# A change to a kernel

A Trainium2 kernel in raw Bass. Each change is traced through the code before it is run; then its result is given, and at the end why.

## The inputs

From the reference program:

~~~python
D_MODEL = 2048
BATCH = 1
SEQ = 256
DEPTH = 1
CHUNK = 64
MIX_WIDTH = D_MODEL
CONV_CH = MIX_WIDTH // 2
SSM_CH = MIX_WIDTH - CONV_CH
CONV_WIDTH = 31
SSM_GROUP_WIDTH = 16
SSM_GROUPS = SSM_CH // SSM_GROUP_WIDTH
SSM_STATE = 64
IN_COLS = 2 * CONV_CH + 2 * SSM_CH
N_GROUPS = 4
EXPERTS_PER_GROUP = 8
TOP_K = 2
D_EXPERT = 512
EPS = 1e-6
kernel_name = 'hymba_conformer_s5_hmoe_trunk'
~~~

The reference program's inputs, by name, type and shape:

~~~text
x: float32 [1, 256, 2048]
c: float32 [1, 2048]
w_ada: float32 [1, 2048, 12288]
b_ada: float32 [1, 12288]
norm1_g: float32 [1, 2048]
w_in: float32 [1, 2048, 4096]
conv_w: float32 [1, 31, 1024]
conv_b: float32 [1, 1024]
conv_ln_g: float32 [1, 1024]
conv_ln_b: float32 [1, 1024]
ssm_a_re: float32 [1, 64, 64]
ssm_a_im: float32 [1, 64, 64]
ssm_b_re: float32 [1, 64, 64, 16]
ssm_b_im: float32 [1, 64, 64, 16]
ssm_c_re: float32 [1, 64, 16, 64]
ssm_c_im: float32 [1, 64, 16, 64]
ssm_d: float32 [1, 1024]
ssm_log_dt: float32 [1, 64]
out_norm_conv_g: float32 [1, 1024]
out_norm_ssm_g: float32 [1, 1024]
w_out: float32 [1, 2048, 2048]
norm2_g: float32 [1, 2048]
router_group_w: float32 [1, 2048, 4]
router_group_b: float32 [1, 4]
router_expert_w: float32 [1, 4, 2048, 8]
router_expert_b: float32 [1, 4, 8]
exp_w_gate: float32 [1, 4, 8, 2048, 512]
exp_w_up: float32 [1, 4, 8, 2048, 512]
exp_w_down: float32 [1, 4, 8, 512, 2048]
final_norm_g: float32 [2048]
~~~

## The kernel

This version passes the check below. Parts that the changes do not touch are left out, as marked.

~~~python
import math
from contextlib import ExitStack
import concourse.bass as bass
from concourse import mybir
ALU = mybir.AluOpType
ACT = mybir.ActivationFunctionType
AX = mybir.AxisListType
F32 = mybir.dt.float32
I32 = mybir.dt.int32
U32 = mybir.dt.uint32
P = 128
D = 2048
T = 256
TT = T // P
KD = D // P
CH = 1024
CT_ = CH // P
TAPS = 31
PAD = TAPS - 1
G, HG, S = 64, 16, 64
PAIRS = G // 2
QUADS = PAIRS // 4
HALF = T // 2
NG, NE, F = 4, 8, 512
EXP = NG * NE
SLOTS = 64
BE = 4
NB = EXP // BE
JOBS = (T // SLOTS) * NB
N = 512
EPS = 1e-6
MAGIC = 1.5 * 2.0 ** 23
TWO_PI_DOWN = 6.283185
PI_DOWN = 3.1415925
# ... lines 35 to 37 left out
RING = 12
UNIT = 2048
A_UNITS, B_UNITS, C_UNITS, D_UNITS = 32, 96, 16, 48
B_ORDER = [8, 9, 10, 11, 0, 1, 2, 3, 4, 5, 6, 7]
def ring_use(n):
    if n < A_UNITS:
        return n % 8, n // 8
    r, s = divmod(n - A_UNITS, RING)
    s = B_ORDER[s]
    return s, r + (4 if s < 8 else 0)
D_BASE = A_UNITS + B_UNITS + C_UNITS
D_USES = [13 if s < 8 else 10 for s in range(RING)]
CHUNKS = [(2048, "u"), (1024, "gate"), (0, "value"), (1536, "gate"), (512, "value"), (2560, "u"),
          (3072, "out_gate"), (3584, "out_gate")]
FIRST_TILE = [0, 0, 0, 4, 4, 4, 0, 4]
U_CHUNKS, VALUE_CHUNKS = (0, 5), (2, 4)
ADA_PARTS = [2, 3, 4, 5]
DRIVE_AT = [4, 5, 7, 8, 24, 26, 28, 30]
READ_AT = [7, 8, 10, 11, 28, 30, 32, 34]
SUM_AT = [25, 27, 29]
SIDE_STEPS = 35
def side_jobs(g):
    return [("drive", q) for q in range(QUADS) if DRIVE_AT[q] == g] + \
        [("read", q) for q in range(QUADS) if READ_AT[q] == g] + \
        [("sum", n) for n in range(3) if SUM_AT[n] == g]
def tile_stored(q):
    return 2 * U_CHUNKS[q // 4] + (q % 4) // 2 + 1
def trunk(nc, a, out):
    ctx = ExitStack()
    with ctx:
        def sb(name, shape, dt=F32):
            return ctx.enter_context(nc.sbuf_tensor(name, shape, dt))
        def sem(name):
            return ctx.enter_context(nc.semaphore(name))
        ring = sb("ring", [P, RING, UNIT])
        KB = 256
        arena = sb("arena", [P, 122 * KB])
        def at(kb, words, parts=P):
            o = int(kb * KB)
            return arena[0:parts, o:o + words]
        hT = at(0, 16 * KB).rearrange("p (k t) -> p k t", k=KD)
        cosT = at(16, 16 * KB).rearrange("p (q t) -> p q t", q=PAIRS)
# ... lines 80 to 103 left out
        x1T = at(0, 16 * KB).rearrange("p (k t) -> p k t", k=KD)
        x1 = at(66, 16 * KB).rearrange("p (t d) -> p t d", t=TT)
        gate1 = at(82, 8 * KB)
        gtmp = at(90, 4 * KB).rearrange("p (b n) -> p b n", b=2)
        xT = at(16, 16 * KB).rearrange("p (k t) -> p k t", k=KD)
        acc = at(32, 16 * KB).rearrange("p (t d) -> p t d", t=TT)
        yexp = at(48, 8 * KB).rearrange("p (n c) -> p n c", n=4)
# ... lines 111 to 113 left out
        onehot = at(0, 2 * KB).rearrange("p (x s) -> p x s", x=TT * BE)
        pick = at(62, 2 * KB).rearrange("p (t s) -> p t s", t=TT)
        wpick = at(64, 2 * KB).rearrange("p (t s) -> p t s", t=TT)
        junk = at(2, 2 * KB)
# ... lines 118 to 125 left out
        g2 = sb("g2", [P, KD])
        mod = sb("mod", [P, 6, KD])
        bada = sb("bada", [P, 4, KD])
        own = sb("own", [P, 32])
# ... lines 130 to 147 left out
        def small(shape, dt_=F32, parts=P):
            words = math.prod(shape)
            v = arena[0:parts, place[0]:place[0] + words]
            place[0] += words
            if dt_ != F32:
                v = v.bitcast(dt_)
            if len(shape) == 2:
                v = v.rearrange("p (a b) -> p a b", a=shape[0])
            if len(shape) == 3:
                v = v.rearrange("p (a b c) -> p a b c", a=shape[0], b=shape[1])
            return v
        before = small([P])
        ones = small([P])
# ... lines 161 to 190 left out
        ps = ctx.enter_context(nc.psum_tensor("ps", [P, 8, N], F32))
        ab_dram = nc.dram_tensor("scale_shift_scratch", [2, D], F32, kind="Internal").ap()
        gate_dram = nc.dram_tensor("gate_scratch", [2, D], F32, kind="Internal").ap()
# ... lines 194 to 298 left out
        wpicks_ready = sem("weighted_picks_ready")
        gathered = sem("tokens_gathered")
        tok_even = sem("tokens_even_stored")
        tok_odd = sem("tokens_odd_stored")
        picks_turned = sem("picks_turned")
        scatter_ready = sem("scatter_ready")
# ... lines 305 to 325 left out
        def col(v):
            return v.rearrange("(p k) -> p k", k=KD)
        def b_unit(n):
            it, s = divmod(n, RING)
            u, kind = divmod(s, 3)
            if kind == 0:
                return ("in", it, u)
            m = it * 8 + 2 * u + kind - 1
            return ("ada", m // KD, m % KD)
        C_ORDER = [(n, q) for n in range(3) for q in (0, 1)] + [(n, q) for n in range(3) for q in (2, 3)] \
            + [(3, q) for q in range(4)]
        OUT_BANKS = [(0, 1), (4, 5), (2, 3), (0, 1)]
        block = ctx.enter_context(nc.Block())
        @block.sync
        def _(sp):
# ... lines 341 to 344 left out
            def start(n, s, dst, src):
                if s in last_user:
                    sp.wait_ge(consumed, last_user[s] + 1)
                last_user[s] = n
                sp.dma_start(dst, src).then_inc(landed[s], 16)
# ... lines 350 to 364 left out
            for m in range(C_UNITS):
# ... lines 366 to 368 left out
                if m == 8:
                    sp.wait_ge(side_done, QUADS)
                    sp.dma_start(x1, a["x"][0].rearrange("(t p) d -> p t d", p=P)).then_inc(x_again, 16)
                start(n, s, ring[:, s, :].rearrange("p (k n) -> p k n", k=4),
                      w_out[:, 4 * q:4 * q + 4, c * N:(c + 1) * N])
            def job_units(j, e0):
                m = 0
                for pr in range(2):
                    for stage in range(3):
                        for u in range(4):
                            for x in range(2):
                                s = m % RING
                                e = e0 + (2 * pr + x)
                                sp.wait_ge(consumed, j * D_UNITS + (D_BASE + m - RING + 1))
                                if stage < 2:
                                    w = (w_gate, w_up)[stage]
                                    src = w[bass.ds(e, 1), :, u * UNIT:(u + 1) * UNIT].rearrange("e p n -> (e p) n")
                                    dst = ring[:, s, :]
# ... lines 387 to 406 left out
        def _(pe):
            mm = nc.tensor.matmul
            def tr(dst, src, k):
                return nc.tensor.transpose(dst, src, ident[0:k, 0:k])
            def ada_unit(n, bank, k):
                s, u = ring_use(n)
                pe.wait_ge(landed[s], 16 * (u + 1))
                for j in range(4):
                    last = mm(ps[32 * j:32 * j + 32, bank, :], ccol[:, k:k + 1].to_broadcast([P, 32]), ring[:, s, j * N:(j + 1) * N],
                              start=(k == 0), stop=(k == KD - 1), skip_group_check=True)
                return last
            def turn_x(b):
                for k in (2 * b, 2 * b + 1):
                    for t in range(TT):
                        pe.wait_ge(x_normed, t + 1)
                        if b >= 4:
                            pe.wait_ge(x_stored, b - 3)
                        o = (k % 2) * T + t * P
                        last = tr(ps[:, 4 + b % 4, o:o + P], xr[:, t, k:D:KD], P)
                last.then_inc(x_turned, 1)
# ... lines 427 to 466 left out
            def channel_sum(n):
                pe.wait_ge(sum_consts, 1)
                pe.wait_ge(reduced, n + 1)
                if n < 3:
                    pe.wait_ge(side_stored, sum(g < SUM_AT[n] for g in READ_AT))
                    if n:
                        pe.wait_ge(sum_kept, n)
                else:
                    pe.wait_ge(drive_read, QUADS)
                mm(ps[:, 3 if n < 3 else 7, 0:T], mean_w, csum, start=True, stop=True).then_inc(sums, 1)
            def side(g):
                for job, q in side_jobs(g):
                    if job == "drive":
# ... lines 480 to 483 left out
                        for c in range(2):
                            for r in range(4):
                                last = mm(ps[:, 4 + r, c * T:(c + 1) * T], driveT[:, c, q, :], apart[:, r, :],
                                          start=True, stop=True)
                        last.then_inc(drive_done, 1)
                    elif job == "read":
# ... lines 490 to 495 left out
                        b = q % 2
                        mm(ps[:, 3, 0:T], skip[:, :], uT[:, q, :], start=True, stop=False, skip_group_check=True)
                        for c, w, x in ((0, 0, 0), (0, 1, 1), (1, 0, 1), (1, 1, 0)):
                            for r in range(4):
                                last = mm(ps[32 * r:32 * r + 32, 3, 0:T], readT[:, c, q, 32 * r:32 * r + 32],
                                          rot[:, b, w, r, x * T:(x + 1) * T], start=False,
                                          stop=(c == 1 and w == 1), skip_group_check=True)
                        last.then_inc(side_done, 1)
                    else:
                        channel_sum(q)
            for it in range(8):
                for u in range(4):
                    for kind in range(3):
                        n = A_UNITS + it * RING + 3 * u + kind
                        s, use = ring_use(n)
                        if kind == 0:
                            pe.wait_ge(landed[s], 16 * (use + 1))
                            for kk in range(4):
                                k = 4 * u + kk
                                if it == 0:
                                    pe.wait_ge(h_ready, k + 1)
                                for j in range(4):
                                    if k == 0 and it > 0 and j % 2 == 0:
                                        pe.wait_ge(chunk_stored, 2 * it - 1 + j // 2)
                                    last = mm(ps[:, j // 2, (j % 2) * T:(j % 2 + 1) * T],
                                              ring[:, s, kk * N + j * P:kk * N + (j + 1) * P], hT[:, k, :],
                                              start=(k == 0 and j % 2 == 0), stop=(k == KD - 1), skip_group_check=True)
                            last.then_inc(consumed, 1)
                            if u == 3:
# ... lines 525 to 537 left out
            def out_units(ms):
                for m in ms:
# ... lines 540 to 550 left out
                    if m == 6:
                        pe.wait_ge(ys_ready, CT_)
                    for kk in range(4):
                        for t in range(TT):
                            if m == 12 and kk == 0:
                                pe.wait_ge(x1_ready, t + 1)
                            first = q == 0 and kk == 0
                            end = q == 3 and kk == 3
                            last = mm(ps[:, OUT_BANKS[c][t], :], src[:, k0 + kk, t * P:(t + 1) * P],
                                      ring[:, s, kk * N:(kk + 1) * N], start=first, stop=end, skip_group_check=True)
                    last.then_inc(consumed, 1)
                    if q == 3:
                        pe.drain().then_inc(out_done, 1)
            def turn_x1(n):
                for t in range(TT):
                    pe.wait_ge(x1_ready, 2 * n + t + 1)
                    for h in range(2):
# ... lines 568 to 571 left out
                        for i in range(2):
                            k = 4 * n + 2 * h + i
                            last = tr(ps[:, 6 + h, i * T + t * P:i * T + (t + 1) * P], x1[:, t, k * P:(k + 1) * P], P)
                        if t == 1:
                            last.then_inc(x1_turned, 1)
            def logits(n):
                for k in range(4 * n, 4 * n + 4):
                    if k < 14:
                        pe.wait_ge(x1_kept, k // 2 + 1)
                    else:
                        pe.wait_ge(x1_last_kept, 1)
                    last = mm(ps[0:NG + EXP, 4, 0:T], wr[:, k, :], x1T[:, k, :], start=(k == 0), stop=(k == KD - 1),
                              skip_group_check=True)
                return last
            out_units([0])
            side(33)
            out_units([1])
            side(34)
            out_units([2, 3])
            channel_sum(3)
            out_units([4])
            pe.wait_ge(ab_landed, 16)
            tr(ps[:, 6, 0:2 * KD], ab_rows, 2 * KD).then_inc(ab_turned, 1)
            out_units(range(5, 10))
            turn_x1(0)
            out_units([10, 11])
            turn_x1(1)
            out_units([12, 13])
            turn_x1(2)
            pe.wait_ge(weights_ready, 1)
            pe.wait_ge(token_consts, 1)
            mm(ps[:, 5, 0:NG + EXP], ones, wrbs, start=True, stop=True).then_inc(lbias_done, 1)
            logits(0)
            logits(1)
            out_units([14, 15])
            logits(2)
            turn_x1(3)
            logits(3).then_inc(logits_done, 1)
            pe.wait_ge(logits_biased, 1)
            for t in range(TT):
                last = tr(ps[:, 1, t * 64:t * 64 + NG + EXP], lgT[:, t * P:(t + 1) * P], NG + EXP)
            last.then_inc(logits_turned, 1)
            pe.wait_ge(sel_ready, 1)
            mm(ps[:, 2, 0:EXP], before, sel[:, 0, 2, :], start=True, stop=True)
            mm(ps[:, 2, EXP:2 * EXP], before, sel[:, 1, 2, :], start=True, stop=False)
            mm(ps[:, 2, EXP:2 * EXP], ones, sel[:, 0, 2, :], start=False, stop=True).then_inc(rank_done, 1)
            mm(ps[:, 3, 0:EXP], ones, sel[:, 0, 2, :], start=True, stop=False)
            mm(ps[:, 3, 0:EXP], ones, sel[:, 1, 2, :], start=False, stop=True).then_inc(counts_done, 1)
            def job(j):
                def gather(pr, u):
                    for k in range(4 * u, 4 * u + 4):
                        if k >= 2:
                            pe.wait_ge((tok_even, tok_odd)[k % 2], j * 16 + 8 * pr + k // 2)
                        for t in range(TT):
                            last = mm(ps[:, 4 + k % 2, 0:P], x1[:, t, k:D:KD], pick[:, t, pr * P:(pr + 1) * P],
                                      start=(t == 0), stop=(t == 1))
                        last.then_inc(gathered, 1)
                pe.wait_ge(picks_ready, j + 1)
                m = 0
                for pr in range(2):
                    gather(pr, 0)
                    for stage in range(3):
                        if stage == 2:
                            pe.wait_ge(hidden_ready, j * 2 + pr + 1)
                            for i in range(4):
                                last = tr(ps[:, 4 + pr, i * P:(i + 1) * P], hid[:, i * P:(i + 1) * P], P)
                            last.then_inc(hidden_turned, 1)
                            pe.wait_ge(hidden_stored, j * 2 + pr + 1)
                        def combine(n):
                            pe.wait_ge(down_stored, j * 8 + pr * 4 + n + 1)
                            if n == 0 and pr == 0:
                                pe.wait_ge(scatter_ready, j + 1)
                            for t in range(TT):
                                if n or pr:
                                    pe.wait_ge(added, j * 16 + pr * 8 + 2 * n + t - 1)
                                mm(ps[:, 6 + t, :], wpickT[:, pr, t * P:(t + 1) * P], yexp[:, n, :],
                                   start=True, stop=True).then_inc(combined, 1)
                        for u in range(4):
                            if stage == 0:
                                if u == 1:
                                    gather(pr, 2)
                                if u == 2:
                                    gather(pr, 3)
                                if u == 3 and pr == 0:
                                    pe.wait_ge(wpicks_ready, j + 1)
                                    pe.wait_ge(added, j * 16)
                                    for p2 in range(2):
                                        for t in range(TT):
                                            last = tr(ps[:, 6 + p2, t * P:(t + 1) * P], wpick[:, t, p2 * P:(p2 + 1) * P], P)
                                    last.then_inc(picks_turned, 1)
                                pe.wait_ge(tok_even, j * 16 + 8 * pr + 2 * u + 2)
                                pe.wait_ge(tok_odd, j * 16 + 8 * pr + 2 * u + 2)
                            for x in range(2):
                                s = (m + x) % RING
                                pe.wait_ge(landed[s], j * 64 + 16 * (D_USES[s] + (m + x) // RING + 1))
                            for kk in range(4):
                                for x in range(2):
                                    s = (m + x) % RING
                                    half = slice(64 * x, 64 * x + 64)
                                    if stage < 2:
                                        k = 4 * u + kk
                                        slot = (2 * pr + x) * SLOTS
                                        last = mm(ps[half, stage, :], xT[:, k, slot:slot + SLOTS],
                                                  ring[:, s, kk * N:(kk + 1) * N], start=(k == 0),
                                                  stop=(k == KD - 1), skip_group_check=True)
                                    else:
                                        last = mm(ps[half, 2 + u % 2, :], hidT[:, kk, half],
                                                  ring[:, s, kk * N:(kk + 1) * N], start=(kk == 0),
                                                  stop=(kk == 3), skip_group_check=True)
                                    if kk == 3:
                                        last.then_inc(consumed, 1)
                            m += 2
                            if stage == 0 and u == 0:
                                gather(pr, 1)
                            if stage == 2:
                                pe.drain().then_inc(down_done, 1)
                                if u >= 1:
                                    combine(u - 1)
                        if stage < 2:
                            pe.drain().then_inc((gate_done, up_done)[stage], 1)
                        else:
                            combine(3)
            with pe.Fori(0, NB) as j:
                job(j)
            pe.wait_ge(jobs_ready, 1)
            n_jobs = pe.value_load(jobn[0:1, 0:1], min_val=NB, max_val=JOBS)
            with pe.If(n_jobs > NB):
                with pe.Fori(NB, n_jobs) as j:
                    job(j)
        @block.scalar
        def _(act):
            A = nc.scalar.activation
            for dst, src in (
                (ldt[:, :], a["ssm_log_dt"][0].rearrange("(r g) -> r g", g=2)),
                (prm[:, 0, :], a["ssm_a_re"][0].rearrange("(r g) s -> r (g s)", g=2)),
                (prm[:, 1, :], a["ssm_a_im"][0].rearrange("(r g) s -> r (g s)", g=2)),
                (bst[:, 0, :], a["ssm_b_re"][0].rearrange("(r g) s h -> r (g s h)", g=2)),
                (bst[:, 1, :], a["ssm_b_im"][0].rearrange("(r g) s h -> r (g s h)", g=2)),
                (cst[:, 0, :, :], a["ssm_c_re"][0].rearrange("(q g) h s -> (g h) q s", q=QUADS)),
                (cst[:, 1, :, :], a["ssm_c_im"][0].rearrange("(q g) h s -> (g h) q s", q=QUADS)),
                (cwst[0:TAPS, :], a["conv_w"][0]),
                (cwst[TAPS:TAPS + 1, :], a["conv_b"]),
                (vst[0:8, :], a["conv_ln_g"][0].rearrange("(c p) -> c p", p=P)),
                (vst[8:16, :], a["conv_ln_b"][0].rearrange("(c p) -> c p", p=P)),
                (vst[16:24, :], a["out_norm_conv_g"][0].rearrange("(c p) -> c p", p=P)),
                (vst[24:32, :], a["out_norm_ssm_g"][0].rearrange("(c p) -> c p", p=P)),
                (vst[32:40, :], a["ssm_d"][0].rearrange("(c p) -> c p", p=P)),
            ):
                act.dma_start(dst, src).then_inc(setup_landed, 16)
            for dst, src in (
                (g1[:, :], col(a["norm1_g"][0])),
                (g2[:, :], col(a["norm2_g"][0])),
# ... lines 724 to 745 left out
            act.wait_ge(angle_ready, 2)
            A(prm[:, 8, :], prm[:, 9, :], ACT.Sin, scale=-1.0, bias=halfpi[0:32, :]).then_inc(angle_ready, 1)
            def ada_copy(n):
                act.wait_ge(ada_done, n + 3)
                if n:
                    act.wait_ge(columns_ready, n)
                nc.scalar.copy(modrow[:, :], ps[:, 2, :]).then_inc(ada_copied, 1)
            act.wait_ge(phase_ready, 1)
            for b in range(8):
# ... lines 755 to 757 left out
                nc.scalar.copy(dst, ps[:, 4 + b % 4, :]).then_inc(bc_stored, 1)
            A(sinT, cosT, ACT.Sin, scale=TWO_PI_DOWN).then_inc(table_sin, 1)
            A(rot128[:, 1, :], rot128[:, 0, :], ACT.Sin, scale=TWO_PI_DOWN).then_inc(table_sin, 1)
            act.wait_ge(table_sin, 2)
            A(cosT, cosT, ACT.Abs).then_inc(table_abs, 1)
            A(rot128[:, 0, :], rot128[:, 0, :], ACT.Abs).then_inc(table_abs, 1)
            act.wait_ge(table_abs, 2)
            A(cosT, cosT, ACT.Sin, scale=-TWO_PI_DOWN, bias=halfpi[:, :]).then_inc(tables_ready, 1)
            A(rot128[:, 0, :], rot128[:, 0, :], ACT.Sin, scale=-TWO_PI_DOWN, bias=halfpi[:, :]).then_inc(tables_ready, 1)
            act.wait_ge(pads_ready, 1)
            KIND = {"u": (ACT.Copy, uT), "gate": (ACT.Sigmoid, zT[:, :, PAD:]), "value": (ACT.Copy, vals),
                    "out_gate": (ACT.Sigmoid, sgT)}
            for g in range(SIDE_STEPS):
                it, u = divmod(g, 4)
                if u == 3 and it < 8:
                    act.wait_ge(chunk_done, it + 1)
                    func, dst = KIND[CHUNKS[it][1]]
# ... lines 775 to 783 left out
                for job, q in side_jobs(g):
# ... lines 785 to 787 left out
                    if job == "sum":
# ... lines 789 to 791 left out
                        else:
                            if q == 2:
                                act.wait_ge(centred, 1)
                            A(stat[:, q % 2, :], ps[:, 3, 0:T], ACT.Sqrt, bias=eps[:, :]).then_inc(sum_kept, 1)
                if g + 1 in DRIVE_AT:
                    q = DRIVE_AT.index(g + 1)
# ... lines 798 to 807 left out
                if g == SUM_AT[1] + 1:
                    act.wait_ge(scaled, 1)
                    for c in range(CT_):
                        A(conv[:, c, :], conv[:, c, :], ACT.Silu, scale=vT[:, 0, c:c + 1],
                          bias=vT[:, 1, c:c + 1]).then_inc(swished, 1)
                    act.wait_ge(swished, CT_)
                    A(sq, conv, ACT.Square).then_inc(squares, 1)
                if g == 14:
                    act.wait_ge(parts_ready, 1)
                    act.dma_start(col(gate_dram[0]), mod[:, 2, :]).then_inc(gate_stored, 16)
                if g == 26:
                    act.wait_ge(parts_ready, 3)
                    for i, part in enumerate((4, 3)):
                        act.dma_start(col(ab_dram[i]), mod[:, part, :]).then_inc(ab_stored, 16)
                if g == 30:
                    act.wait_ge(ab_stored, 32)
# ... lines 824 to 840 left out
            act.wait_ge(scaled, 1)
            A(stat[:, 1, :], ps[:, 7, 0:T], ACT.Sqrt, bias=eps[:, :]).then_inc(sum_kept, 1)
            act.wait_ge(parts_ready, 4)
            act.dma_start(col(gate_dram[1]), mod[:, 5, :]).then_inc(gate_stored, 16)
            def turned(n, h):
                act.wait_ge(x1_turned, 2 * n + h + 1)
                nc.scalar.copy(x1T[:, 4 * n + 2 * h:4 * n + 2 * h + 2, :].rearrange("p k t -> p (k t)"),
                               ps[:, 6 + h, :]).then_inc(x1_kept, 1)
            def square_x1(c):
                for t in range(TT):
                    n = 2 * c + t
                    act.wait_ge(x1_ready, n + 1)
                    if n:
                        act.wait_ge(x1_squares, n)
                    A(x1sq, x1[:, t, c * N:(c + 1) * N], ACT.Square,
                      accum_out=ss[:, t * 4 + c:t * 4 + c + 1]).then_inc(x1_squares, 1)
            square_x1(0)
            square_x1(1)
            for c in range(3):
                for h in range(2):
                    turned(c, h)
                if c == 0:
                    square_x1(2)
            square_x1(3)
            turned(3, 0)
            act.wait_ge(n2_var, 1)
            A(rstd[:, 2:4], rstd[:, 0:2], ACT.Sqrt).then_inc(n2_root, 1)
            act.wait_ge(logits_done, 1)
            nc.scalar.copy(lgT[:, :], ps[0:NG + EXP, 4, 0:T]).then_inc(logits_biased, 1)
            act.wait_ge(exp_in, 1)
            A(rt[:, :, 0:4], rt[:, :, 0:4], ACT.Exp).then_inc(exp_done, 1)
            act.wait_ge(exp_in, 2)
            A(rt[:, :, 6:7], rt[:, :, 5:6], ACT.Exp).then_inc(exp_done, 1)
            act.wait_ge(counts_done, 1)
            nc.scalar.copy(counts, ps[:, 3, 0:EXP]).then_inc(counts_ready, 1)
            for t in range(TT):
                nc.scalar.copy(acc[:, t, :], x1[:, t, :]).then_inc(acc_ready, 1)
            act.wait_ge(gate_stored, 32)
            act.dma_start(gate2, gate_dram[1:2, :].to_broadcast([P, D])).then_inc(gate2_landed, 16)
            act.dma_start(fgain, a["final_norm_g"].rearrange("(o d) -> o d", o=1).to_broadcast([P, D])).then_inc(gain_landed, 16)
            def job(j):
                for pr in range(2):
                    for k in range(1, KD, 2):
                        act.wait_ge(gathered, j * 2 * KD + pr * KD + k + 1)
                        A(xT[:, k, pr * P:(pr + 1) * P], ps[:, 5, 0:P], ACT.Identity, scale=mod[:, 4, k:k + 1],
                          bias=mod[:, 3, k:k + 1]).then_inc(tok_odd, 1)
                    act.wait_ge(gate_done, j * 2 + pr + 1)
                    A(silu, ps[:, 0, :], ACT.Silu).then_inc(gate_silu, 1)
                    act.wait_ge(hidden_turned, j * 2 + pr + 1)
                    nc.scalar.copy(hidT.rearrange("p j s -> p (j s)"), ps[:, 4 + pr, :]).then_inc(hidden_stored, 1)
                for m in range(8):
                    n, t = divmod(m, 2)
                    act.wait_ge(added, j * 16 + 8 + m + 1)
                    act.wait_ge(fin_sq, j * 8 + m)
                    A(junk, acc[:, t, n * N:(n + 1) * N], ACT.Square, accum_out=ss[:, t * 4 + n:t * 4 + n + 1]).then_inc(fin_sq, 1)
            with act.Fori(0, NB) as j:
                job(j)
            act.wait_ge(jobs_ready, 1)
            n_jobs = act.value_load(jobn[0:1, 0:1], min_val=NB, max_val=JOBS)
            with act.If(n_jobs > NB):
                with act.Fori(NB, n_jobs) as j:
                    job(j)
            act.wait_ge(fin_var, 1)
            A(rstd[:, 2:4], rstd[:, 0:2], ACT.Sqrt).then_inc(fin_root, 1)
        @block.gpsimd
        def _(pool):
            gp_ = nc.gpsimd
            n = [0]
            def link(ins):
                n[0] += 1
                ins.then_inc(pool_order, 1)
                pool.wait_ge(pool_order, n[0])
            link(gp_.memset(ident[:, :], 0.0))
            link(gp_.affine_select(out=ident[:, :], in_=ident[:, :], compare_op=ALU.not_equal, fill=1.0, base=0,
                                   pattern=[[-1, P]], channel_multiplier=1))
            link(gp_.iota(iota_i, pattern=[[1, P]], base=0, channel_multiplier=0))
            link(gp_.iota(part_i, pattern=[[0, 1]], base=0, channel_multiplier=1))
            link(gp_.memset(halfpi[:, :], math.pi / 2))
            gp_.memset(eps[:, :], EPS).then_inc(consts_ready, 1)
            gp_.memset(at(114, 8 * KB), 0.0).then_inc(blocks_zero, 1)
            def diagonal(q):
                if q:
                    pool.wait_ge(side_done, q)
                gp_.tensor_scalar(skip[:, :], ident[:, :], vT[:, 4, q:q + 1], None, ALU.mult).then_inc(skip_ready, 1)
            def columns(n):
# ... lines 926 to 929 left out
                while w > 1:
                    link(gp_.tensor_tensor(row[:, 0:w, :], row[:, 0:w, :], row[:, w:2 * w, :], ALU.add))
                    w //= 2
                part = mod[:, ADA_PARTS[n], :]
                gp_.tensor_tensor(part, row[:, 0, :], row[:, 1, :], ALU.add).then_inc(columns_ready, 1)
                pool.wait_ge(columns_ready, n + 1)
# ... lines 936 to 944 left out
            def z_tiles(h):
                pool.wait_ge(chunk_stored, 2 * VALUE_CHUNKS[h] + 2)
                z = zT[:, 4 * h:4 * h + 4, PAD:]
                return gp_.tensor_tensor(z, z, vals, ALU.mult).then_inc(z_ready, 1)
            pool.wait_ge(bc_turned, 8)
            gp_.memset(apart, 0.0).then_inc(apart_zero, 1)
# ... lines 951 to 988 left out
            def row_sums(dst):
                w = JOBS // 2
                while w:
                    link(gp_.tensor_tensor(jm[:, :, 0:w], jm[:, :, 0:w], jm[:, :, w:2 * w], ALU.add))
                    w //= 2
                link(gp_.tensor_copy(dst, jm[:, :, 0]))
# ... lines 995 to 1007 left out
        def _(dve):
            V = nc.vector
            n = [0]
            def link(ins):
                n[0] += 1
                ins.then_inc(vec_order, 1)
                dve.wait_ge(vec_order, n[0])
# ... lines 1015 to 1033 left out
            def by_group(v):
                return v.rearrange("p (g s) -> p g s", g=2)
            V.tensor_tensor(by_group(red), by_group(re), dtb, ALU.mult).then_inc(decay_in, 1)
            link(V.tensor_tensor(by_group(ang), by_group(im), dtb, ALU.mult))
# ... lines 1038 to 1081 left out
            for c, (p1, p2, op) in enumerate(((b_re, b_im, ALU.subtract), (b_im, b_re, ALU.add))):
                link(V.tensor_tensor(m1, p1, fr, ALU.mult))
                link(V.tensor_tensor(m2, p2, fi, ALU.mult))
                for g in range(2):
                    half = slice(64 * g, 64 * g + 64)
                    ins = V.tensor_tensor(bdiag[half, c, :, g, :], m1[half], m2[half], op)
                    if c == 1 and g == 1:
                        ins.then_inc(bdiag_ready, 1)
                    else:
# ... lines 1091 to 1098 left out
            def columns(bank, part):
                dve.wait_ge(ada_done, bank + 1)
                link(V.tensor_tensor(modrow[:, :].rearrange("p (i k) -> p i k", k=KD),
                                     ps[:, bank, :].rearrange("p (i k) -> p i k", k=KD),
                                     own[:, :].unsqueeze(2).to_broadcast([P, 32, KD]), ALU.mult))
                link(V.tensor_reduce(mod[:, part, :], modrow[:, :].rearrange("p (i k) -> p k i", k=KD), AX.X, ALU.add))
            dve.wait_ge(late_landed, 16 * 4)
            columns(0, 1)
            link(V.tensor_tensor(mod[:, 1, :], mod[:, 1, :], bada1[:, 1, :], ALU.add))
            link(V.scalar_tensor_tensor(mod[:, 1, :], mod[:, 1, :], 1.0, g1[:, :], ALU.add, ALU.mult))
            dve.wait_ge(x_stored, 8)
            columns(1, 0)
            link(V.tensor_tensor(mod[:, 0, :], mod[:, 0, :], bada1[:, 0, :], ALU.add))
            for k in range(KD):
                V.tensor_scalar(hT[:, k, :], hT[:, k, :], mod[:, 1, k:k + 1], mod[:, 0, k:k + 1], ALU.mult,
                                ALU.add).then_inc(h_ready, 1)
            dve.wait_ge(bc_stored, 8)
# ... lines 1116 to 1173 left out
            def over_tiles(v):
                return v.unsqueeze(1).to_broadcast([P, CT_, T])
            def add_tiles(v):
                V.tensor_reduce(csum, v.rearrange("p c t -> p t c"), AX.X, ALU.add).then_inc(reduced, 1)
            def centre():
                dve.wait_ge(sum_kept, 1)
                V.tensor_tensor(conv, conv, over_tiles(stat[:, 0, :]), ALU.subtract).then_inc(centred, 1)
            def add_squares(n):
                dve.wait_ge(squares, n)
                dve.wait_ge(sums, n)
                add_tiles(sq)
            def scale_conv():
                dve.wait_ge(sum_kept, 2)
                dve.wait_ge(centred, 1)
                link(V.reciprocal(stat[:, 1, :], stat[:, 1, :]))
                V.tensor_tensor(conv, conv, over_tiles(stat[:, 1, :]), ALU.mult).then_inc(scaled, 1)
            def norm_conv():
                dve.wait_ge(sum_kept, 3)
                link(V.reciprocal(stat[:, 0, :], stat[:, 0, :]))
                for c in range(CT_):
                    V.scalar_tensor_tensor(conv[:, c, :], conv[:, c, :], vT[:, 2, c:c + 1], stat[:, 0, :], ALU.mult,
                                           ALU.mult).then_inc(yc_ready, 1)
# ... lines 1196 to 1225 left out
            for m in range(8):
                c, t = divmod(m, 2)
                if m == 4:
                    dve.wait_ge(wr_ready, 2)
                    scale, shift = (ab[:, i * KD:(i + 1) * KD].unsqueeze(2).to_broadcast([P, KD, NG + EXP]) for i in range(2))
                    link(V.tensor_tensor(wrb, wr, shift, ALU.mult))
                    link(V.tensor_reduce(wrbs, wrb.rearrange("p k e -> p e k"), AX.X, ALU.add))
                    V.tensor_tensor(wr, wr, scale, ALU.mult).then_inc(weights_ready, 1)
                dve.wait_ge(out_done, c + 1)
                link(V.tensor_tensor(gtmp[:, t, :], ps[:, OUT_BANKS[c][t], :], gate1[:, c * N:(c + 1) * N], ALU.mult))
                cc = slice(c * N, (c + 1) * N)
                V.tensor_tensor(x1[:, t, cc], x1[:, t, cc], gtmp[:, t, :], ALU.add).then_inc(x1_ready, 1)
                dve.wait_ge(x1_ready, m + 1)
            dve.wait_ge(x1_turned, 8)
# ... lines 1240 to 1275 left out
                                        ALU.mult, ALU.add))
            io = iota[:, 0:EXP].unsqueeze(1).to_broadcast([P, TT, EXP])
            for i in range(2):
                link(V.tensor_tensor(sel[:, :, i, :], io, rt[:, :, 8 + i:9 + i].to_broadcast([P, TT, EXP]), ALU.is_equal))
            V.tensor_tensor(sel[:, :, 2, :], sel[:, :, 0, :], sel[:, :, 1, :], ALU.add).then_inc(sel_ready, 1)
            dve.wait_ge(exp_done, 2)
            link(V.tensor_reduce(rt[:, :, 10:11], rt[:, :, 0:4], AX.X, ALU.add))
            link(V.tensor_scalar(rt[:, :, 11:12], rt[:, :, 6:7], 1.0, None, ALU.add))
            link(V.tensor_tensor(rt[:, :, 10:11], rt[:, :, 10:11], rt[:, :, 11:12], ALU.mult))
            link(V.reciprocal(rt[:, :, 12:13], rt[:, :, 10:11]))
            link(V.tensor_tensor(rt[:, :, 13:14], rt[:, :, 12:13], rt[:, :, 6:7], ALU.mult))
            dve.wait_ge(sel_ready, 1)
            for i in range(2):
                link(V.tensor_tensor(sel[:, :, i, :], sel[:, :, i, :], rt[:, :, 12 + i:13 + i].to_broadcast([P, TT, EXP]),
                                     ALU.mult))
            link(V.tensor_tensor(comb[:, :, :], sel[:, :, 0, :], sel[:, :, 1, :], ALU.add))
            dve.wait_ge(rank_done, 1)
            link(V.scalar_tensor_tensor(rank[:, :, :], ps[:, 2, 0:2 * EXP].rearrange("p (t e) -> p t e", t=TT), 1.0,
                                        sel[:, :, 2, :], ALU.add, ALU.mult))
            link(V.tensor_scalar(rank[:, :, :], rank[:, :, :], 1.0, None, ALU.subtract))
            JOB_STEPS = 4
            def job(j, e0, first_rank):
                c = [0]
                def step(ins):
                    c[0] += 1
                    ins.then_inc(job_order, 1)
                    dve.wait_ge(job_order, j * JOB_STEPS + c[0])
                ranks = rankc.rearrange("p t e -> p (t e)")
                if first_rank is None:
                    step(V.tensor_copy(rankc[:, :, :], rank[:, :, bass.ds(e0, BE)]))
                else:
                    step(V.tensor_scalar(rankc[:, :, :], rank[:, :, bass.ds(e0, BE)], first_rank, None, ALU.subtract))
                each = [P, TT * BE, SLOTS]
                step(V.tensor_tensor(onehot, iota[:, 0:SLOTS].unsqueeze(1).to_broadcast(each),
                                     ranks.unsqueeze(2).to_broadcast(each), ALU.is_equal))
                V.tensor_tensor(pick, onehot.rearrange("p (t e) s -> p t (e s)", t=TT),
                                rstd[:, 0:2].unsqueeze(2).to_broadcast([P, TT, BE * SLOTS]), ALU.mult).then_inc(picks_ready, 1)
                for pr in range(2):
                    for k in range(0, KD, 2):
                        dve.wait_ge(gathered, j * 2 * KD + pr * KD + k + 1)
                        V.tensor_scalar(xT[:, k, pr * P:(pr + 1) * P], ps[:, 4, 0:P], mod[:, 4, k:k + 1],
                                        mod[:, 3, k:k + 1], ALU.mult, ALU.add).then_inc(tok_even, 1)
                    if pr == 0:
                        step(V.tensor_copy(rankc[:, :, :], comb[:, :, bass.ds(e0, BE)]))
                        V.tensor_tensor(wpick.rearrange("p t (e s) -> p (t e) s", e=BE), onehot,
                                        ranks.unsqueeze(2).to_broadcast(each), ALU.mult).then_inc(wpicks_ready, 1)
                        dve.wait_ge(picks_turned, j + 1)
                        step(V.tensor_copy(wpickT[:, 0, :], ps[:, 6, 0:T]))
                        V.tensor_copy(wpickT[:, 1, :], ps[:, 7, 0:T]).then_inc(scatter_ready, 1)
                    dve.wait_ge(up_done, j * 2 + pr + 1)
                    dve.wait_ge(gate_silu, j * 2 + pr + 1)
                    V.tensor_tensor(hid, silu, ps[:, 1, :], ALU.mult).then_inc(hidden_ready, 1)
                    for n in range(5):
                        if n < 4:
                            if n == 0 and pr == 0:
                                dve.wait_ge(gate2_landed, 16)
                                dve.wait_ge(acc_ready, TT)
                            dve.wait_ge(down_done, j * 8 + pr * 4 + n + 1)
                            V.tensor_tensor(yexp[:, n, :], ps[:, 2 + n % 2, :], gate2[:, n * N:(n + 1) * N],
                                            ALU.mult).then_inc(down_stored, 1)
                        if n:
                            for t in range(TT):
                                m = 2 * (n - 1) + t
                                cc = slice((n - 1) * N, n * N)
                                dve.wait_ge(combined, j * 16 + pr * 8 + m + 1)
                                V.tensor_tensor(acc[:, t, cc], acc[:, t, cc], ps[:, 6 + t, :], ALU.add).then_inc(added, 1)
                                dve.wait_ge(added, j * 16 + pr * 8 + m + 1)
                assert c[0] == JOB_STEPS
            with dve.Fori(0, NB) as j:
                job(j, j * BE, None)
            dve.wait_ge(jobs_ready, 1)
            n_jobs = dve.value_load(jobn[0:1, 0:1], min_val=NB, max_val=JOBS)
            with dve.If(n_jobs > NB):
                with dve.Fori(NB, n_jobs) as j:
                    e0 = dve.value_load(jobi[0:1, bass.ds(j, 1)], min_val=0, max_val=EXP - BE)
                    job(j, e0, jobtab[:, 1, bass.ds(j, 1)])
            dve.wait_ge(gain_landed, 16)
            dve.wait_ge(fin_sq, n_jobs * 8)
            link(V.tensor_reduce(rstd[:, 0:2], ss[:, :].rearrange("p (t c) -> p t c", t=TT), AX.X, ALU.add))
            V.tensor_scalar(rstd[:, 0:2], rstd[:, 0:2], 1.0 / D, EPS, ALU.mult, ALU.add).then_inc(fin_var, 1)
# ... lines 1356 to 1362 left out
NAMES = ["x", "c", "w_ada", "b_ada", "norm1_g", "w_in", "conv_w", "conv_b", "conv_ln_g", "conv_ln_b", "ssm_a_re",
# ... lines 1364 to 1366 left out
def kernel(**inputs):
# ... lines 1368 to 1372 left out
    for name in NAMES:
        arr = np.ascontiguousarray(inputs[name])
        arrays[f"in_{name}"] = arr
        aps[name] = nc.dram_tensor(f"in_{name}", arr.shape, mybir.dt.from_np(arr.dtype), kind="ExternalInput").ap()
    out = nc.dram_tensor("out_x", [1, T, D], F32, kind="ExternalOutput").ap()
    trunk(nc, aps, out)
    got = run_bass_kernel_spmd(nc, [arrays], core_ids=[0])
    return got.results[0]["out_x"]
~~~

## The check

Each version is built for the chip and then run in the instruction-level simulator with its race detector on. The run must end, and the outputs must be finite and agree with the reference within bounds. A version can fail by a data race, a semaphore race, a deadlock, NaN or inf, wrong values, a read of memory that it has not written, or a refusal by the build. The simulator fills memory that was never written with NaN and refuses most reads of bytes that still belong to an earlier tile. The race detector takes semaphore waits and drains, with what follows from them, as order. Queue order serves between TensorE's matmuls and transposes, except in the row-tile case below; on another engine it does not order a compute instruction's write after an earlier compute instruction's read, whatever the distance. It also counts as data races, when nothing orders them, two engines on one PSUM bank and 32-partition quadrant, reads included; two matmuls from different row tiles of one tiling mode into one bank and quadrant; and two Pool instructions in which different Q7 cores both read or both write the same 16 partitions, the cores being counted from each operand's start partition. A wait on an engine's compute instruction covers its earlier compute instructions. Most reads of SBUF or PSUM bytes last written under another tensor's name are refused, padding included.

## Change 1, to the kernel above

~~~diff
--- before.py
+++ after.py
@@ -618,12 +618,14 @@
             mm(ps[:, 3, 0:EXP], ones, sel[:, 0, 2, :], start=True, stop=False)
             mm(ps[:, 3, 0:EXP], ones, sel[:, 1, 2, :], start=False, stop=True).then_inc(counts_done, 1)
             def job(j):
+                def quarter(k):
+                    return ps[:, 4 + k % 2, (k // 2 % 4) * P:(k // 2 % 4 + 1) * P]
                 def gather(pr, u):
                     for k in range(4 * u, 4 * u + 4):
-                        if k >= 2:
-                            pe.wait_ge((tok_even, tok_odd)[k % 2], j * 16 + 8 * pr + k // 2)
+                        if k >= 8:
+                            pe.wait_ge((tok_even, tok_odd)[k % 2], j * 16 + 8 * pr + k // 2 - 3)
                         for t in range(TT):
-                            last = mm(ps[:, 4 + k % 2, 0:P], x1[:, t, k:D:KD], pick[:, t, pr * P:(pr + 1) * P],
+                            last = mm(quarter(k), x1[:, t, k:D:KD], pick[:, t, pr * P:(pr + 1) * P],
                                       start=(t == 0), stop=(t == 1))
                         last.then_inc(gathered, 1)
                 pe.wait_ge(picks_ready, j + 1)
@@ -648,11 +650,9 @@
                                    start=True, stop=True).then_inc(combined, 1)
                         for u in range(4):
                             if stage == 0:
-                                if u == 1:
-                                    gather(pr, 2)
-                                if u == 2:
-                                    gather(pr, 3)
-                                if u == 3 and pr == 0:
+                                if u < 3:
+                                    gather(pr, u + 1)
+                                elif pr == 0:
                                     pe.wait_ge(wpicks_ready, j + 1)
                                     pe.wait_ge(added, j * 16)
                                     for p2 in range(2):
@@ -681,8 +681,6 @@
                                     if kk == 3:
                                         last.then_inc(consumed, 1)
                             m += 2
-                            if stage == 0 and u == 0:
-                                gather(pr, 1)
                             if stage == 2:
                                 pe.drain().then_inc(down_done, 1)
                                 if u >= 1:
@@ -882,7 +880,7 @@
                 for pr in range(2):
                     for k in range(1, KD, 2):
                         act.wait_ge(gathered, j * 2 * KD + pr * KD + k + 1)
-                        A(xT[:, k, pr * P:(pr + 1) * P], ps[:, 5, 0:P], ACT.Identity, scale=mod[:, 4, k:k + 1],
+                        A(xT[:, k, pr * P:(pr + 1) * P], ps[:, 5, (k // 2 % 4) * P:(k // 2 % 4 + 1) * P], ACT.Identity, scale=mod[:, 4, k:k + 1],
                           bias=mod[:, 3, k:k + 1]).then_inc(tok_odd, 1)
                     act.wait_ge(gate_done, j * 2 + pr + 1)
                     A(silu, ps[:, 0, :], ACT.Silu).then_inc(gate_silu, 1)
@@ -1313,7 +1311,7 @@
                 for pr in range(2):
                     for k in range(0, KD, 2):
                         dve.wait_ge(gathered, j * 2 * KD + pr * KD + k + 1)
-                        V.tensor_scalar(xT[:, k, pr * P:(pr + 1) * P], ps[:, 4, 0:P], mod[:, 4, k:k + 1],
+                        V.tensor_scalar(xT[:, k, pr * P:(pr + 1) * P], ps[:, 4, (k // 2 % 4) * P:(k // 2 % 4 + 1) * P], mod[:, 4, k:k + 1],
                                         mod[:, 3, k:k + 1], ALU.mult, ALU.add).then_inc(tok_even, 1)
                     if pr == 0:
                         step(V.tensor_copy(rankc[:, :, :], comb[:, :, bass.ds(e0, BE)]))
~~~

### Trace

1. The hunks in order.
- PE `job`: adds `quarter(k)`, a PSUM slice in bank 4 + k%2 at columns (k//2%4)·128. The wait in `gather` moves from `k >= 2` on `... + k // 2` to `k >= 8` on `... + k // 2 - 3`, and the matmul target becomes `quarter(k)`.
- PE stage 0: `gather(pr, u + 1)` now stands at the head of u = 0, 1, 2; the `picks_turned` block remains for u = 3, pr = 0 through `elif pr == 0`.
- PE: the later `gather(pr, 1)` after u = 0 is removed.
- ACT: the odd-k read of bank 5 moves to the quarter's columns.
- DVE: the even-k read of bank 4 moves likewise.

2. Addresses. For k = 0..15, k//2%4 runs 0,0,1,1,2,2,3,3,0,0,1,1,2,2,3,3. The last quarter is columns 384..511, inside the 512 fp32 bank. DVE handles even k in bank 4 with the same formula, ACT handles odd k in bank 5. Writer and reader agree for each k: k = 6 writes bank 4 columns 384..511 and DVE reads those; k = 13 writes bank 5 columns 256..383 and ACT reads those. Shapes are [P,128] on both sides, fp32, legal for DVE and ACT reading PSUM.

3. Do PE writes and the readers now share a bank with nothing ordering them? Before the change, `if k >= 2` waited on `j * 16 + 8 * pr + k // 2`, so the write for k came after the read of k−2 in that bank. Now take j = 0, pr = 0: `gather(0, 0)` issues k = 0, 1, 2, 3 without any token wait. k = 0 writes bank 4 columns 0..127 and increments `gathered` to 1. DVE passes `dve.wait_ge(gathered, 1)` and reads bank 4 columns 0..127. PE meanwhile writes k = 1 in bank 5 and k = 2 in bank 4 columns 128..255.

4. Is there any order between DVE's read for k = 0 and PE's write for k = 2? DVE's read needs `gathered` at 1, which the k = 0 matmul gives. PE's k = 2 matmuls are held by no wait: `if k >= 8` skips them, and between them stand only k = 1 matmuls. Nothing orders the read before the write. The reverse order is not there either: DVE's wait for k = 0 asks for 1, not 3. Both touch bank 4 and all four quadrants (128 output rows, M = 128 from `x1[:, t, k:D:KD]`, that is 2048/16 = 128 columns). The Trainium skill's PSUM page states that a collision goes by bank and quadrant, not by address, and that disjoint columns in the bank still collide. The stated check counts two engines on one PSUM bank and quadrant as a race. So disjoint quarters do not separate them.

5. The same holds for ACT in bank 5. ACT waits `gathered` ≥ 2 for k = 1 and reads bank 5 columns 0..127; PE's k = 3 writes bank 5 columns 128..255 with no wait. Also unordered.

6. Could an earlier wait delay PE so that the read must be done? The waits before k = 2 in job 0 are `pe.wait_ge(picks_ready, j + 1)` only, which precedes k = 0. `picks_ready` is met by DVE before DVE starts its token reads. Waits on `landed` and `tok_even` come only after `gather(pr, 0)` and now `gather(pr, 1)`. None stands between k = 0 and k = 2. DVE's wait is on `gathered`, met after PE's k = 0, so on a plain schedule DVE starts the read while PE is issuing k = 1 to k = 7. The overlap is not a rare timing.

7. `start=(t == 0)` within a shared bank: does the k = 2 start harm the k = 0 data? Per the PSUM page, `first_mm` clears the written bits over the bank and quadrants and leaves data. k = 0's group is already closed at t = 1 when k = 2 starts, since matmuls on PE run in program order. So no sum is lost and the values stay right.

8. Wait values. k = 8 waits for `tok_even` ≥ 16j + 8pr + 1: DVE has read k = 0, whose columns k = 8 reuses. k = 9 waits for `tok_odd` ≥ +1, ACT's k = 1. k = 14 waits for +4: read of k = 6, columns 384..511. The count is exact for reuse of a quarter. For k = 10, however, it asks for +2, so the reads of k = 4 and k = 6 in bank 4 may still be pending; the bank conflict recurs there.

9. Deadlock? In u = 0, `gather(pr, 1)` issues k = 4..7 without waits, then `tok_even` ≥ 16j + 8pr + 2 needs k = 0 and 2, already gathered. In u = 1, `gather(pr, 2)` asks up to k = 11: +2, k = 2 and 3 read. Then `tok_even` ≥ +4 needs k = 6, gathered. In u = 2, `gather(pr, 3)` asks up to +4, then +6 needs k = 10. In u = 3 it needs +8, k = 14, gathered. Each is met, so no cycle. The 16 increments of `gathered` per pr stay, so 32 per job as `j * 2 * KD` demands.

10. Reuse across pr. `gather(1, 0)` writes k = 0 in bank 4 columns 0..127 with no token wait. Bank 4 in pr = 0 was last used by the hidden transposes, `ps[:, 4 + pr, ...]`, read by ACT's `hidden_stored`, and PE waited for `hidden_stored` ≥ 2j + 1. DVE's token reads of pr = 0 were closed by the u = 3 wait for +8. For pr = 1 the transposes use bank 5, closed the same way by `hidden_stored` ≥ 2j + 2. These edges hold.

11. `wpickT` block: with u = 3 and pr = 0 it fires as before; with u = 3 and pr = 1 neither branch runs. The `added` and `wpicks_ready` waits stay. DVE's `wpicks_ready` comes after its k = 14 token, gathered in u = 2, so it can be met.

12. Forecast. The semaphore counts and the columns are consistent, and values would come out right where accesses are compared by address. The fault is the bank: PE's k = 2 matmul into bank 4 against DVE's k = 0 read of bank 4, and k = 3 against ACT's k = 1 in bank 5, are unordered from the first job on. The detector counts this as a data race, and it is present on every schedule as a missing order. The forecast is a data race on a PSUM bank.

Verdict before the run: it fails with a data race (chance of passing: 3 in 100).

### Result

The version failed with a data race.

~~~text
PsumBankConflict: PSUM bank conflict (core 0): DVE READ(ps) and the earlier PE WRITE(ps) both use PSUM bank 4, partitions 0-31, and nothing orders them: the earlier instruction is PE instruction #1404 and engine DVE is only synchronized with PE instructions through #1396.
Prior Instruction I-2822 :  PE Matmult out=[dt.float32@ps_set+2304:[[4096, 128], [1, 128]]] in=[dt.float32@arena_set+16128:[[31232, 128], [1, 128]], dt.float32@arena_set+18948:[[31232, 128], [16, 128]]] start_tensor_calc=False stop_tensor_calc=True tile_size=(128, 128) tile_position=(0, 0)  update:S[tokens_gathered]++1
Current Instruction I-5794 : DVE TensorScalarPtr wait:S[tokens_gathered]>=R[DVE_tmp_5791] out=[dt.float32@arena_set+4096:[[31232, 128], [1, 128]]] in=[dt.float32@ps_set+2048:[[4096, 128], [1, 128]], dt.float32@mod_set+64:[[96, 128], [1, 1]], dt.float32@mod_set+48:[[96, 128], [1, 1]]] op0=AluOpType.mult reverse0=False op1=AluOpType.add reverse1=False apply_transpose=False is_tensor_scalar_addr=False is_scalar_tensor_tensor=False is_tensor_tensor_scan=False negate_second_output=False  update:S[tokens_even_stored]++1
~~~

## Trying a fix

Steps 3 and 4 found this. DVE's read at `ps_set+2048` is k = 0, ordered only through PE #1396; #1404 writes `ps_set+2304`, k = 4, also in bank 4. Each bank needs alternating batches: two writes, then their reads, also in ACT's bank 5.

~~~diff
--- before.py
+++ after.py
@@ -623,6 +623,6 @@
                 def gather(pr, u):
                     for k in range(4 * u, 4 * u + 4):
-                        if k >= 8:
-                            pe.wait_ge((tok_even, tok_odd)[k % 2], j * 16 + 8 * pr + k // 2 - 3)
+                        if k >= 4:
+                            pe.wait_ge((tok_even, tok_odd)[k % 2], j * 16 + 8 * pr + k // 4 * 2)
                         for t in range(TT):
                             last = mm(quarter(k), x1[:, t, k:D:KD], pick[:, t, pr * P:(pr + 1) * P],
@@ -880,5 +880,5 @@
                 for pr in range(2):
                     for k in range(1, KD, 2):
-                        act.wait_ge(gathered, j * 2 * KD + pr * KD + k + 1)
+                        act.wait_ge(gathered, j * 2 * KD + pr * KD + k // 4 * 4 + 4)
                         A(xT[:, k, pr * P:(pr + 1) * P], ps[:, 5, (k // 2 % 4) * P:(k // 2 % 4 + 1) * P], ACT.Identity, scale=mod[:, 4, k:k + 1],
                           bias=mod[:, 3, k:k + 1]).then_inc(tok_odd, 1)
@@ -1311,5 +1311,5 @@
                 for pr in range(2):
                     for k in range(0, KD, 2):
-                        dve.wait_ge(gathered, j * 2 * KD + pr * KD + k + 1)
+                        dve.wait_ge(gathered, j * 2 * KD + pr * KD + k // 4 * 4 + 3)
                         V.tensor_scalar(xT[:, k, pr * P:(pr + 1) * P], ps[:, 4, (k // 2 % 4) * P:(k // 2 % 4 + 1) * P], mod[:, 4, k:k + 1],
                                         mod[:, 3, k:k + 1], ALU.mult, ALU.add).then_inc(tok_even, 1)
~~~

DVE starts a batch after its second even write, ACT after its second odd one, and PE enters a bank again only after both reads of the previous batch. `gather(pr, 0)` needs no token, and every later gather asks only for reads of a complete batch, so no cycle arises. The u = 3 wait for 8 still closes both banks before the transposes. The new risk is a wrong count; the traced counts agree, leaving mainly a hidden second fault. Chance of passing: 93 in 100.

The patched version passed the check.

The pass confirms order between each bank's writes and reads, in the loop order of change 1; it was not run on a chip. The patch cures the fault. It gives up write-ahead: four k before a token wait, where change 1 had eight. "Each bank needs alternating batches: two writes" is too strong: the kernel before the change used batches of one. No run tested ACT's hunk alone, so it is not separately proven.

## Why change 1 failed

The deciding rule comes from the check and the Trainium skill's PSUM page: a conflict goes by bank and quadrant, so disjoint columns do not separate PE from DVE or ACT. In the kernel before the change, `if k >= 2` made each write from k = 2 on wait for the read of k − 2 in its bank. On a chip, the page says, accesses that overlap in time raise an error and mostly give the reader wrong data.

The trace in hindsight. Steps 3 and 4 decided it, and both hold. They paired the k = 0 read with the write of k = 2, while the message names a later write to the same bank; both lack an order for the same reason. The failing run shows neither step 5's bank 5 pair nor step 8's k = 10 against the pending reads of k = 4 and k = 6. The patched version has neither: readers wait for both writes of a batch, and PE waits for both reads before the next. The failing run stopped at the conflict and left step 9's deadlock question open. The patched version ran to its end with each of these waits in the same place and at least as high as in change 1, so change 1's waits could not deadlock either, which agrees with step 9.

To carry over. When a change packs several slices into one PSUM bank and relaxes a reuse wait to guard only the slice, check that waits order every write to that bank and quadrant, whatever its columns, before or after each access of another engine to it.
